# A change to a kernel

A Trainium2 kernel in raw Bass. Each change is traced through the code before it is run; then its result is given, and at the end why.

## The inputs

From the reference program:

~~~python
D_MODEL = 1024
BATCH = 1
SEQ = 1024
DEPTH = 1
N_MEM = 256
EPS = 1e-6
NEG_INF = -1e30
Q_BLOCK = 128
MLA_HEADS = 8
MLA_NOPE = 64
MLA_ROPE = 32
MLA_V = 64
MLA_Q_RANK = 256
MLA_KV_RANK = 128
ROPE_THETA = 10000.0
NSA_HEADS = 8
NSA_KV_GROUPS = 2
NSA_HD = 64
CMP_LEN = 32
CMP_STRIDE = 16
CMP_HIDDEN = 128
SLC_LEN = 64
SLC_TOPK = 16
WIN = 512
FORCE_SCORE = 1e9
REL_BUCKETS = 32
REL_MAX_EXACT = 16
REL_MAX_DIST = 512
MEM_HEADS = 4
MEM_HD = 64
N_EXPERTS = 32
TOP_K = 4
D_FF = 1024
SWIGLU_LIMIT = 7.0
SWIGLU_ALPHA = 1.702
MOE_BLOCK = 128
D_MIX = MLA_HEADS * MLA_V + NSA_HEADS * NSA_HD
IN_SPLIT_SIZES = (MLA_Q_RANK, MLA_KV_RANK, MLA_ROPE, NSA_HEADS * NSA_HD) + (NSA_KV_GROUPS * NSA_HD,) * 6 + (3 * NSA_HEADS,)
IN_COLS = sum(IN_SPLIT_SIZES)
kernel_name = "hymba_mla_nsa_t5bias_memxattn_gptoss_moe"
~~~

The reference program's inputs, by name, type and shape:

~~~text
x: float32 [1, 1024, 1024]
mem: float32 [1, 256, 1024]
g_attn_norm: float32 [1, 1024]
w_in: float32 [1, 1024, 1720]
g_cq: float32 [1, 256]
w_uq: float32 [1, 256, 768]
g_ckv: float32 [1, 128]
w_ukv: float32 [1, 128, 1024]
g_q_mla: float32 [1, 96]
g_k_mla: float32 [1, 96]
cmp_k_pos: float32 [1, 32, 64]
cmp_k_w1: float32 [1, 32, 64, 128]
cmp_k_w2: float32 [1, 128, 64]
cmp_v_pos: float32 [1, 32, 64]
cmp_v_w1: float32 [1, 32, 64, 128]
cmp_v_w2: float32 [1, 128, 64]
g_q_nsa: float32 [1, 64]
g_k_nsa: float32 [1, 64]
rel_table: float32 [32, 8]
g_out_mla: float32 [1, 512]
g_out_nsa: float32 [1, 512]
w_out: float32 [1, 1024, 1024]
g_mem_norm: float32 [1, 1024]
g_mem_src: float32 [1, 1024]
w_mq: float32 [1, 1024, 256]
w_mkv: float32 [1, 1024, 512]
g_mq: float32 [1, 64]
g_mk: float32 [1, 64]
w_mo: float32 [1, 256, 1024]
g_moe_norm: float32 [1, 1024]
router_w: float32 [1, 1024, 32]
router_b: float32 [1, 32]
w_gate_up: float32 [1, 32, 1024, 2048]
b_gate_up: float32 [1, 32, 2048]
w_down: float32 [1, 32, 1024, 1024]
b_down: float32 [1, 32, 1024]
~~~

## The kernel

This version passes the check below. Parts that the changes do not touch are left out, as marked.

~~~python
from contextlib import ExitStack
import numpy as np
import concourse.bass as bass
from concourse import mybir
F32 = mybir.dt.float32
U32 = mybir.dt.uint32
I32 = mybir.dt.int32
ALU = mybir.AluOpType
ACT = mybir.ActivationFunctionType
AX = mybir.AxisListType
P = 128
D = 1024
S = 1024
NT = S // P
KD = D // P
EPS = 1e-6
NEG = -1e30
HM, NOPE, ROPE, VD = 8, 64, 32, 64
QK = NOPE + ROPE
QR, KVR = 256, 128
HN, G, HD = 8, 2, 64
# ... lines 22 to 26 left out
N_MEM, MH, MHD = 256, 4, 64
NE, TOPK, FF = 32, 4, 1024
LIMIT, ALPHA = 7.0, 1.702
# ... lines 30 to 34 left out
PASS = 256
NPASS = NE + (S * TOPK - NE) // PASS
NOBODY = 1 << 20
CAP = S
CREDIT = 16
# ... lines 40 to 43 left out
    def __init__(self, eng, sem, turn=0, per=0):
        self.eng, self.sem, self.base, self.per, self.n = eng, sem, turn * per, per, 0
# ... lines 46 to 51 left out
def bcast(ap, shape):
    return ap.to_broadcast(shape)
def hold(eng, sem):
    eng.sem_inc(sem)
# ... lines 56 to 58 left out
    e.sb = lambda n, s, d=F32: ctx.enter_context(nc.sbuf_tensor(n, s, d))
    e.sems, e.plain_sems = [], []
    def sem(name):
        e.sems.append(nc.alloc_semaphore(name=name))
        return e.sems[-1]
# ... lines 64 to 71 left out
    e.sem = sem
    e.ps = ctx.enter_context(nc.psum_tensor("ps" + str(nc.next_id()), [P, 8, 512], F32))
# ... lines 74 to 76 left out
        sb, sem, ps = add_tools(nc, e, ctx)
# ... lines 78 to 82 left out
        s_in, s_tab, s_rows, s_rowsum = sem("u_in"), sem("u_table"), sem("u_rows"), sem("u_row_done")
        s_out = sem("u_rev_stored")
# ... lines 85 to 118 left out
        sb, sem, ps = add_tools(nc, e, ctx)
# ... lines 120 to 124 left out
        ident = sb("ident_a", [P, P])
# ... lines 126 to 396 left out
def stage_compress(nc, e):
    with ExitStack() as ctx:
        sb, sem, ps = add_tools(nc, e, ctx)
        ident = sb("ident_c", [P, P])
# ... lines 401 to 414 left out
        s_in, s_ps, s_dv, s_act, s_out = (sem("c_" + n) for n in ("in", "pe", "dve", "act", "stored"))
        with nc.Block() as block:
# ... lines 417 to 465 left out
            def _(dve):
                n = [0]
                def step(ins):
                    ins.then_inc(s_dv, 1)
                    n[0] += 1
                    dve.wait_ge(s_dv, CREDIT + n[0])
# ... lines 472 to 491 left out
def stage_attend(nc, e):
# ... lines 493 to 507 left out
    with ExitStack() as ctx:
        sb, sem, ps = add_tools(nc, e, ctx)
        plain = e.dma_sem
        ident = sb("ident_t", [P, P])
# ... lines 512 to 528 left out
        s_s, s_m, s_p, s_o, s_y, s_dch = (plain("t_" + n) for n in ("scores", "max", "probs", "out", "y", "dve_chain"))
# ... lines 530 to 549 left out
        with nc.Block() as block:
            @block.gpsimd
            def _(pool):
                pool.memset(sc[:, :, :, :], 0.0).then_inc(s_set, 1)
            @block.sync
            def _(sp):
# ... lines 556 to 563 left out
                def load_nsa(hp):
                    k, g = hp % 2, hp // 2
                    sp.dma_start(qn[:, k, :], e.d_qn_flat[2 * hp:2 * hp + 2].rearrange("h d n -> (h d) n")).then_inc(s_ln[k], 16)
                    for h in range(2):
                        half = slice(h * HD, (h + 1) * HD)
# ... lines 569 to 600 left out
            def _(pe):
                def scores(u):
# ... lines 603 to 609 left out
                    for piece, c0, w in pieces(u):
                        if piece >= 2:
                            pe.wait_ge(s_m, 2 * (piece - 1))
                        for h in range(2):
                            half = slice(h * HD, (h + 1) * HD)
                            out = ps[:, 2 * (piece % 2) + h, 0:w]
                            cols = slice(lo + c0, lo + c0 + w)
                            rows = slice(q * P, (q + 1) * P)
# ... lines 618 to 624 left out
                def turn(u, g):
# ... lines 626 to 633 left out
                def values(u):
# ... lines 635 to 641 left out
                    for n, t in enumerate(ts):
                        for h in range(2):
                            out = ps[h * VD:(h + 1) * VD, 6 + u % 2, 0:P]
                            cols = slice(n * P, (n + 1) * P)
# ... lines 646 to 680 left out
            def _(act):
# ... lines 682 to 708 left out
            def _(dve):
                n = [0]
                def step(ins):
                    ins.then_inc(s_dch, 1)
                    n[0] += 1
                    dve.wait_ge(s_dch, n[0])
# ... lines 715 to 773 left out
def stage_memory(nc, e):
    with ExitStack() as ctx:
        sb, sem, ps = add_tools(nc, e, ctx)
        MT = N_MEM // P
        ident = sb("ident_m", [P, P])
# ... lines 779 to 784 left out
        kk = sb("kk", [P, MH, MHD])
        none = sb("none", [P, 2 * NE * CAP // P], U32)
        s_in, s_pe, s_act, s_dv, s_z, s_k = (sem("m_" + n) for n in ("in", "pe", "act", "dve", "rows_unused", "key"))
        with nc.Block() as block:
            @block.sync
            def _(sp):
# ... lines 791 to 799 left out
            def _(pool):
# ... lines 801 to 803 left out
            def _(act):
# ... lines 805 to 813 left out
            def _(dve):
                n = [0]
                def step(ins):
                    ins.then_inc(s_dv, 1)
                    n[0] += 1
                    dve.wait_ge(s_dv, CREDIT + n[0])
# ... lines 820 to 844 left out
            def _(pe):
# ... lines 846 to 859 left out
def stage_mix(nc, e):
    with ExitStack() as ctx:
        sb, sem, ps = add_tools(nc, e, ctx)
        NX = NT
        ident, before, ones = sb("ident_x", [P, P]), sb("before", [P, P]), sb("ones", [P, P])
# ... lines 865 to 885 left out
        s_y, s_x = [sem(f"x_y{i}") for i in range(2)], [sem(f"x_x{i}") for i in range(NX)]
        s_h3st = [sem(f"x_h3_stored{i}") for i in range(2)]
        s_sc, s_dv, s_ak = e.dma_sem("x_scattered"), sem("x_dve"), sem("x_act")
# ... lines 889 to 895 left out
        with nc.Block() as block:
            @block.sync
            def _(sp):
# ... lines 899 to 931 left out
            def _(pool):
# ... lines 933 to 943 left out
            def _(act):
                n = [0]
                def step(ins):
                    ins.then_inc(s_ak, 1)
                    n[0] += 1
                    act.wait_ge(s_ak, C + n[0])
# ... lines 950 to 980 left out
            def _(dve):
                n = [0]
                def step(ins):
                    ins.then_inc(s_dv, 1)
                    n[0] += 1
                    dve.wait_ge(s_dv, C + n[0])
                def wait(name, k, per=1):
                    dve.wait_ge(m[name], C + per * (k + 1))
                def halves(ap):
                    return ap.rearrange("p (c n) -> p c n", c=2)
                def turned(dst, src, gain):
                    d4 = dst.rearrange("p (c n) d -> p c n d", c=2)
                    s4 = src.rearrange("p c (n d) -> p c n d", d=P)
                    if gain is None:
                        return dve.tensor_copy(d4, s4)
                    return dve.tensor_tensor(d4, s4, bcast(gain.rearrange("p (c n) -> p c n", c=2).unsqueeze(3), [P, 2, 4, P]), ALU.mult)
# ... lines 997 to 1093 left out
            def _(pe):
                def wait(name, k, per=1):
                    if k is not None and k >= 0:
                        pe.wait_ge(m[name], C + per * (min(k, NT - 1) + 1))
                def turn(src, bank):
# ... lines 1099 to 1106 left out
                for t in range(NT + DEEP - 1):
# ... lines 1108 to 1112 left out
                    if b is not None:
# ... lines 1114 to 1117 left out
                        project(h2T, w_mq, slice(0, MH * MHD), 6).then_inc(m["q"], 1)
                    if d is not None:
                        wait("h3", d)
                        wait("p", t - 2, MH)
                        turn(h3[:, d % 2, :], 4).then_inc(m["h3T"], 1)
# ... lines 1123 to 1129 left out
                    if d is not None:
                        wait("h3Td", d)
                        wait("gmT", d - 1)
                        project(h3T, rw, slice(0, NE), 7).then_inc(m["lg"], 1)
# ... lines 1134 to 1145 left out
                    if a is not None:
                        project(yT, w_out, slice(512, 1024), 3).then_inc(m["o1"], 1)
# ... lines 1148 to 1154 left out
                    if d is not None:
# ... lines 1156 to 1158 left out
                        pe.transpose(ps[0:NE, 7, 2 * NE:2 * NE + P], gm[:, :], ident[:, :]).then_inc(m["rk"], 1)
# ... lines 1160 to 1179 left out
                    if c is not None:
# ... lines 1181 to 1183 left out
                        project(oT, w_mo, slice(512, 1024), 1, n=2).then_inc(m["mo"], 1)
                    if a is not None:
                        wait("h2", a)
                        wait("x3", t - 3)
                        turn(h2[:, :], 2).then_inc(m["h2T"], 1)
def stage_plan(nc, e):
    with ExitStack() as ctx:
# ... lines 1191 to 1198 stand in the diff
            def _(pool):
                give_credit(pool, e.sems)
            @block.sync
# ... lines 1202 to 1209 stand in the diff
            @block.vector
            def _(dve):
                n = [0]
                def step(ins):
                    ins.then_inc(s_dv, 1)
# ... lines 1215 to 1221 stand in the diff
                for k in range(1, CAP // PASS):
                    step(dve.tensor_scalar(a[:, :], cnt[:, :], float(k * PASS), None, ALU.is_gt))
                    step(dve.tensor_tensor(npas[:, :], npas[:, :], a[:, :], ALU.add))
                step(dve.tensor_tensor_scan(ends[:, :], ones[:, :], npas[:, :], 0.0, ALU.mult, ALU.add))
# ... lines 1226 to 1233 left out
                step(dve.tensor_reduce(r[:, 3:4], a[:, :], AX.X, ALU.add))
                step(dve.tensor_tensor(r[:, 6:7], r[:, 3:4], r[:, 2:3], ALU.subtract))
                step(dve.tensor_scalar(r[:, 6:7], r[:, 6:7], 0.0, None, ALU.max))
# ... lines 1237 to 1243 stand in the diff
        NCH = 4
        JD = FF // P
        CF = FF // NCH
        FULL, HALF, QUARTER = P, P // 2, P // 4
        ident = sb("ident_e", [P, P])
        wg = sb("wg", [P, NCH, KD, 512])
        wd = sb("wd", [P, NCH, 2, D])
        src, dst = sb("src", [P, 2, 2], U32), sb("dst", [P, 2, 2], U32)
# ... lines 1252 to 1258 stand in the diff
            ("ident", "source_rows", "target_rows", "rowsT", "rowsT_copied", "rows_set"))
# ... lines 1260 to 1287 stand in the diff
                return
            half = len(sizes) // 2
            with eng.If(n > sizes[half - 1]):
# ... lines 1291 to 1317 stand in the diff
                sp.dma_start(ident[:, :], e.c_ident).then_inc(s_id, 16)
                with sp.Fori(0, NPASS) as i:
                    n = rows_left(sp, i)
                    ex = expert(sp, i)
# ... lines 1322 to 1336 stand in the diff
                sp.wait_ge(s_all, NPASS)
                for t in range(NT):
                    if t >= NCH:
                        sp.wait_ge(s_free, t - NCH + 1)
                    sp.dma_start(wg[:, t % NCH, :, :].rearrange("p a b -> p (a b)"),
                                 e.d_ys[t * P * TOPK:(t + 1) * P * TOPK, :].rearrange("(p k) n -> p (k n)", k=TOPK)).then_inc(s_yr[t % NCH], 16)
            @block.gpsimd
            def _(pool):
                give_credit(pool, e.sems)
                def gather(i):
# ... lines 1347 to 1350 left out
                    for b in range(2):
                        pool.indirect_dma_start(out=xg[:, b, :], out_offset=None, in_=e.d_h3, bounds_check=S - 1, oob_is_err=False,
                                                in_offset=bass.IndirectOffsetOnAxis(ap=src[:, b, 0:1], axis=0)).then_inc(s_x, 16)
# ... lines 1354 to 1356 left out
                with pool.Fori(0, NPASS) as i:
                    n = rows_left(pool, i)
                    with pool.If(n > 0):
# ... lines 1360 to 1362 left out
                        pool.wait_ge(s_y, CREDIT + 2 * i + 2)
                        hold(pool, e.pool_passed)
                        for b in range(2):
                            pool.indirect_dma_start(out=e.d_ys, out_offset=bass.IndirectOffsetOnAxis(ap=dst[:, b, 1:2], axis=0),
                                                    in_=ys[:, b, :], in_offset=None, bounds_check=S * TOPK - 1, oob_is_err=False).then_inc(s_st, 16)
                        pool.wait_ge(s_st, 32 * i + 32)
                        pool.sem_inc(s_sd)
                        pool.sem_inc(s_all)
            @block.scalar
# ... lines 1372 to 1391 stand in the diff
                            act.wait_ge(s_x, 32 * i + 32)
                            hold(act, e.act_passed)
                            sources(i + 1, first_slot(act, i + 1))
                            act.wait_ge(s_sd, CREDIT + i)
                            hold(act, e.act_passed)
# ... lines 1397 to 1416 stand in the diff
                act.wait_ge(s_out, 16 * NT)
            @block.vector
            def _(dve):
                dve.memset(aT[:, :, :], 0.0).then_inc(s_xset, 1)
                dve.memset(ys[:, :, :], 0.0).then_inc(s_xset, 1)
                dve.wait_ge(s_xset, CREDIT + 3)
                with dve.Fori(0, NPASS) as i:
                    n = rows_left(dve, i)
                    with dve.If(n > 0):
# ... lines 1426 to 1446 stand in the diff
                                wait(s_u)
# ... lines 1448 to 1470 stand in the diff
                    for k in range(TOPK):
                        if TOPK * t + k:
                            dve.wait_ge(s_sum, TOPK * t + k)
                        dve.scalar_tensor_tensor(e.x3[:, t, :], yr[:, k, :], e.g4[:, t, k:k + 1], e.x3[:, t, :], ALU.mult, ALU.add).then_inc(s_sum, 1)
                    dve.wait_ge(s_sum, TOPK * t + TOPK)
                    dve.sem_inc(s_free)
            @block.tensor
            def _(pe):
                def turn_rows(i, nb, busy=None):
                    pe.wait_ge(s_x, 32 * i + 32)
# ... lines 1481 to 1573 stand in the diff
        e.d_qm, e.d_km, e.d_vm = d("d_qm", [HM, QK, S]), d("d_km", [HM, QK, S]), d("d_vm", [HM, S, VD])
        e.d_qn_flat = d("d_qn", [HN, HD, S])
        e.d_qn = [e.d_qn_flat[p::2] for p in range(2)]
        e.d_kn, e.d_cn = d("d_kn", [2, G * HD, S]), d("d_cn", [2, G * HD, S])
        e.d_vn = [d("d_vs", [G, S, HD]), d("d_vw", [G, S, HD])]
# ... lines 1579 to 1585 stand in the diff
        stage_setup(nc, e)
        stage_memory(nc, e)
# ... lines 1588 to 1594 left out
def shape_constants():
# ... lines 1596 to 1602 left out
    half = ROPE // 2
# ... lines 1604 to 1606 left out
    return {
# ... lines 1608 to 1616 left out
        "c_post2": f([QK ** -0.5] * HM + [1.0] * HM),
        "c_cvalid": f((np.arange(P) >= CMP_LEN - 1)[:, None]),
# ... lines 1619 to 1624 stand in the diff
    import concourse.bacc as bacc
    from concourse.bass_utils import run_bass_kernel_spmd as run
# ... lines 1627 to 1629 left out
    dram = {name: nc.dram_tensor("in_" + name, a.shape, mybir.dt.from_np(a.dtype), kind="ExternalInput").ap()
# ... lines 1631 to 1633 left out
    e.g_ckv, e.w_ukv, e.g_q_mla, e.g_k_mla, e.cmp_k_pos, e.cmp_k_w1 = (dram[n] for n in 'g_ckv w_ukv g_q_mla g_k_mla cmp_k_pos cmp_k_w1'.split())
    e.cmp_k_w2, e.cmp_v_pos, e.cmp_v_w1, e.cmp_v_w2, e.g_q_nsa, e.g_k_nsa = (dram[n] for n in 'cmp_k_w2 cmp_v_pos cmp_v_w1 cmp_v_w2 g_q_nsa g_k_nsa'.split())
    e.rel_table, e.g_out_mla, e.g_out_nsa, e.w_out, e.g_mem_norm, e.g_mem_src = (dram[n] for n in 'rel_table g_out_mla g_out_nsa w_out g_mem_norm g_mem_src'.split())
    e.w_mq, e.w_mkv, e.g_mq, e.g_mk, e.w_mo, e.g_moe_norm = (dram[n] for n in 'w_mq w_mkv g_mq g_mk w_mo g_moe_norm'.split())
# ... lines 1638 to 1644 stand in the diff
    return r.results[0]["out_0"]
~~~

## The check

Each version is built for the chip and then run in the instruction-level simulator with its race detector on. The run must end, and the outputs must be finite and agree with the reference within bounds. A version can fail by a data race, a semaphore race, a deadlock, NaN or inf, wrong values, a read of memory that it has not written, or a refusal by the build. The simulator fills memory that was never written with NaN and refuses most reads of bytes that still belong to an earlier tile. The race detector takes semaphore waits and drains, with what follows from them, as order. Queue order serves between TensorE's matmuls and transposes, except in the row-tile case below; on another engine it does not order a compute instruction's write after an earlier compute instruction's read, whatever the distance. It also counts as data races, when nothing orders them, two engines on one PSUM bank and 32-partition quadrant, reads included; two matmuls from different row tiles of one tiling mode into one bank and quadrant; and two Pool instructions in which different Q7 cores both read or both write the same 16 partitions, the cores being counted from each operand's start partition. A wait on an engine's compute instruction covers its earlier compute instructions. Most reads of SBUF or PSUM bytes last written under another tensor's name are refused, padding included.

## Change 1, to the kernel above

~~~diff
--- before.py
+++ after.py
@@ -1191,8 +1191,9 @@
         sb, sem, ps = add_tools(nc, e, ctx)
         iota, pidx, ones = sb("iota_p", [P, NE]), sb("pidx", [P, 1]), sb("ones_p", [P, NE])
         a, npas, ends, done, eq = (sb(n, [P, NE]) for n in ("a", "npas", "ends", "donep", "eq"))
-        r = sb("r", [P, 8])
-        plan = sb("plan_f", [P, 4], I32)
+        r = sb("r", [P, 12])
+        steps, over = sb("steps", [P, 4, 7]), sb("over", [P, 3, 7])
+        plan = sb("plan_f", [P, 8], I32)
         s_in, s_dv, s_out = sem("p_in"), sem("p_dve"), sem("p_out")
         with nc.Block() as block:
             @block.gpsimd
@@ -1202,8 +1203,9 @@
             def _(sp):
                 sp.dma_start(iota[:, :], e.c_iota.partition_broadcast(P)).then_inc(s_in, 16)
                 sp.dma_start(pidx[:, :], e.c_pidx).then_inc(s_in, 16)
-                sp.wait_ge(s_dv, CREDIT + 25)
-                sp.dma_start(e.d_plan.rearrange("(p n) -> p n", n=4), plan[:, :]).then_inc(s_out, 16)
+                sp.dma_start(steps[:, :, :], e.c_steps.partition_broadcast(P)).then_inc(s_in, 16)
+                sp.wait_ge(s_dv, CREDIT + 28)
+                sp.dma_start(e.d_plan.rearrange("(p n) -> p n", n=8), plan[:, :]).then_inc(s_out, 16)
                 sp.wait_ge(s_out, CREDIT + 16)
                 sp.dma_start(e.plan[:, :], e.d_plan.rearrange("(o n) -> o n", o=1)).then_inc(s_out, 16)
                 sp.wait_ge(s_out, CREDIT + 32)
@@ -1215,7 +1217,7 @@
                     n[0] += 1
                     dve.wait_ge(s_dv, CREDIT + n[0])
                 cnt = e.cnt
-                dve.wait_ge(s_in, CREDIT + 32)
+                dve.wait_ge(s_in, CREDIT + 48)
                 step(dve.memset(ones[:, :], 1.0))
                 step(dve.memset(r[:, :], 0.0))
                 step(dve.tensor_scalar(npas[:, :], cnt[:, :], 0.0, None, ALU.is_gt))
@@ -1237,7 +1239,10 @@
                 step(dve.tensor_scalar(r[:, 4:5], r[:, 0:1], float(NE - 1), None, ALU.min))
                 step(dve.scalar_tensor_tensor(r[:, 5:6], r[:, 4:5], float(CAP), r[:, 2:3], ALU.mult, ALU.add))
                 step(dve.tensor_scalar(r[:, 5:6], r[:, 5:6], float(NE * CAP - PASS), None, ALU.min))
-                step(dve.tensor_copy(plan[:, :], r[:, 4:8]))
+                step(dve.tensor_scalar(over[:, 0, :], steps[:, 0, :], r[:, 6:7], None, ALU.is_lt))
+                step(dve.tensor_tensor(steps[:, 1:4, :], steps[:, 1:4, :], bcast(over[:, 0:1, :], [P, 3, 7]), ALU.mult))
+                step(dve.tensor_reduce(r[:, 7:10], steps[:, 1:4, :], AX.X, ALU.add))
+                step(dve.tensor_copy(plan[:, :], r[:, 4:12]))
 def stage_experts(nc, e):
     with ExitStack() as ctx:
         sb, sem, ps = add_tools(nc, e, ctx)
@@ -1252,7 +1257,7 @@
         xg, xT = sb("xg", [P, 2, D]), sb("xT_e", [P, KD, PASS])
         bias = sb("bias", [P, 2 * FF])
         gu, gg, ss, uu, vv = sb("gu", [P, 2 * CF]), sb("gg", [P, CF]), sb("ss", [P, CF]), sb("uu", [P, CF]), sb("vv", [P, CF])
-        aa = sb("aa", [P, 2, CF])
+        aa = sb("aa", [P, 7, CF])
         aT = sb("aT", [P, JD, PASS])
         ys = sb("ys_e", [P, 2, D])
         s_id, s_src, s_dst, s_xT, s_xTc, s_xset = (sem("e_" + n) for n in
@@ -1260,28 +1265,26 @@
         s_x, s_st = e.dma_sem("e_rows"), e.dma_sem("e_stored")
         s_wg = [sem(f"e_wg{c}") for c in range(NCH)]
         s_wd = [sem(f"e_wd{c}") for c in range(NCH)]
-        s_bias, s_gu, s_rd, s_g, s_u, s_v, s_sig, s_a, s_aT, s_aTc = (sem("e_" + n) for n in
-            ("bias", "gate_up", "gate_up_read", "gate", "up", "product", "sigmoid", "act", "actT", "actT_copied"))
-        s_down, s_y, s_sd = (sem("e_" + n) for n in ("down", "y", "scatter_done"))
+        s_bias, s_g, s_u, s_v, s_sig = (sem("e_" + n) for n in ("bias", "gate", "up", "product", "sigmoid"))
+        s_gu, s_rd, s_a, s_aT, s_aTc = ({k: sem(f"e_{n}_{k}") for k in "qghf"} for n in ("gate_up", "gate_up_read", "act", "actT", "actT_copied"))
+        s_down = [sem(f"e_down{b}") for b in range(2)]
+        s_y, s_sd = sem("e_y"), sem("e_scatter_done")
         s_all = e.dma_sem("e_all_scattered")
         s_yr, s_sum, s_free, s_out = [e.dma_sem(f"f_in{b}") for b in range(NCH)], e.dma_sem("f_sum"), e.dma_sem("f_read"), e.dma_sem("f_stored")
         U = 8
-        W = 16
-        F0 = [(FULL, c, 0) for c in range(NCH)]
-        ARMS = {HALF: [(HALF, 0, 0), (HALF, 1, 0)],
-                HALF + QUARTER: [(QUARTER, 0, HALF), (HALF, 0, 0), (HALF, 1, 0)],
-                FULL: F0,
-                FULL + QUARTER: [(QUARTER, 0, FULL)] + F0,
-                FULL + HALF: [(HALF, 0, FULL), (HALF, 1, FULL)] + F0,
-                2 * FULL: [(FULL, c, b * P) for c in range(NCH) for b in range(2)]}
-        WEIGHTS_USED = {HALF: (8, 8), HALF + QUARTER: (1, 7, 8), FULL: (4, 4, 4, 4), FULL + QUARTER: (1, 3, 4, 4, 4),
-                        FULL + HALF: (1, 1, 2, 4, 4, 4), 2 * FULL: (2,) * 8}
+        SEG = {"q": (P // 4, 192, 1), "g": (P // 2, 192, 2), "h": (P // 2, 128, 2), "f": (P, 0, 4)}
+        BANK = {"q": (1,), "g": (0, 1), "h": (0, 1), "f": (0, 1, 0, 1)}
+        AA = {"q": (4,), "g": (5, 6), "h": (2, 3), "f": (0, 1, 0, 1)}
+        ACT_BANK = {"q": (2,), "g": (2, 4), "h": (3, 7), "f": (6, 7, 6, 7)}
+        ARMS = {64: "h", 96: "qh", 128: "f", 160: "qf", 192: "hf", 224: "qhf", 256: "ghf"}
         def rows_left(eng, i):
-            return eng.value_load(e.plan[0:1, bass.ds(4 * i + 2, 1)], min_val=0, max_val=CAP)
+            return eng.value_load(e.plan[0:1, bass.ds(8 * i + 2, 1)], min_val=0, max_val=CAP)
         def expert(eng, i):
-            return eng.value_load(e.plan[0:1, bass.ds(4 * i, 1)], min_val=0, max_val=NE - 1)
+            return eng.value_load(e.plan[0:1, bass.ds(8 * i, 1)], min_val=0, max_val=NE - 1)
         def first_slot(eng, i):
-            return eng.value_load(e.plan[0:1, bass.ds(4 * i + 1, 1)], min_val=0, max_val=NE * CAP - PASS)
+            return eng.value_load(e.plan[0:1, bass.ds(8 * i + 1, 1)], min_val=0, max_val=NE * CAP - PASS)
+        def flag(eng, i, n):
+            return eng.value_load(e.plan[0:1, bass.ds(8 * i + 3 + n, 1)], min_val=0, max_val=1)
         def by_rows(eng, n, body, sizes=tuple(sorted(ARMS))):
             if len(sizes) == 1:
                 body(sizes[0])
@@ -1291,27 +1294,14 @@
                 by_rows(eng, n, body, sizes[half:])
             with eng.Else():
                 by_rows(eng, n, body, sizes[:half])
-        def by_blocks(eng, n, body):
-            with eng.If(n > P):
-                with eng.If(n > P + P // 2):
-                    body((P, P))
-                with eng.Else():
-                    body((P, P // 2))
-            with eng.Else():
-                with eng.If(n > P // 2):
-                    body((P,))
-                with eng.Else():
-                    body((P // 2,))
-        def last(m, arm):
-            return m == len(arm) - 1
-        def count(m, arm):
-            return U - len(arm) + 1 if last(m, arm) else 1
-        def added(m, arm):
-            return U - len(arm) + 1 if m == len(arm) - 2 else 1
-        def turned(m, arm):
-            return m + 1 if m < len(arm) - 2 else U - len(arm) + 1 + m
-        def bank_of(m, arm):
-            return (m + len(arm)) % 2
+        def units(rows):
+            return [(k, j) for k in ARMS[rows] for j in range(SEG[k][2])]
+        def absent(rows):
+            return [k for k in "qghf" if k not in ARMS[rows]]
+        def upto(rows, m):
+            return U if m == len(units(rows)) - 1 else m + 1
+        def count(rows, m):
+            return U - m if m == len(units(rows)) - 1 else 1
         with nc.Block() as block:
             @block.sync
             def _(sp):
@@ -1322,15 +1312,19 @@
                     with sp.If(n > 0):
                         one = bass.ds(ex, 1)
                         for c in range(NCH):
-                            sp.wait_ge(s_gu, CREDIT + W * i + 4 * (c + 1) - W)
+                            sp.wait_ge(s_gu["h"], CREDIT + 2 * i + c // 2 + 1 - 2)
+                            hold(sp, e.sp_passed)
+                            sp.wait_ge(s_gu["f"], CREDIT + 4 * i + c + 1 - 4)
                             hold(sp, e.sp_passed)
                             sp.dma_start(wg[:, c, :, :], e.w_gate_up[0][one, :, c * 512:(c + 1) * 512].rearrange("o (k p) n -> p (o k) n", p=P)).then_inc(s_wg[c], 16)
-                        sp.wait_ge(s_rd, CREDIT + U * i)
-                        hold(sp, e.sp_passed)
+                        for k in "qghf":
+                            sp.wait_ge(s_rd[k], CREDIT + SEG[k][2] * i)
+                            hold(sp, e.sp_passed)
                         sp.dma_start(bias[:, :], e.b_gate_up[0][one, :].rearrange("o n -> (o n)").partition_broadcast(P)).then_inc(s_bias, 16)
                         for c in range(NCH):
-                            sp.wait_ge(s_down, CREDIT + NCH * i + c + 1 - NCH)
-                            hold(sp, e.sp_passed)
+                            for b in range(2):
+                                sp.wait_ge(s_down[b], CREDIT + NCH * i + c + 1 - NCH)
+                                hold(sp, e.sp_passed)
                             sp.dma_start(wd[:, c, :, :], e.w_down[0][one, c * 256:(c + 1) * 256, :].rearrange("o (p k) n -> p (o k) n", p=P)).then_inc(s_wd[c], 16)
                     with sp.Else():
                         sp.sem_inc(s_all)
@@ -1372,20 +1366,34 @@
             def _(act):
                 def sources(i, slot):
                     act.dma_start(src[:, :, :], e.d_tok[bass.ds(slot, PASS), :].rearrange("(b p) o -> p b o", p=P)).then_inc(s_src, 16)
-                def copy_rows(i, w):
+                def copy_rows(i, moves):
                     for k in range(4):
                         act.wait_ge(s_xT, CREDIT + 4 * i + k + 1)
-                        act.wait_ge(s_gu, CREDIT + W * i)
-                        act.activation(xT[:, 2 * k:2 * k + 2, 0:w], ps[:, 7 - k % 2, :].rearrange("p (k n) -> p k n", k=2)[:, :, 0:w], ACT.Copy).then_inc(s_xTc, 1)
-                def copy_act(i, m, arm):
-                    kind, c, t0 = arm[m]
-                    act.wait_ge(s_aT, CREDIT + U * i + turned(m, arm))
+                        for s in "hf":
+                            act.wait_ge(s_gu[s], CREDIT + SEG[s][2] * i)
+                        for at, to, w in moves:
+                            cp = act.activation(xT[:, 2 * k:2 * k + 2, to:to + w], ps[:, 7 - k % 2, :].rearrange("p (k n) -> p k n", k=2)[:, :, at:at + w], ACT.Copy)
+                        cp.then_inc(s_xTc, 1)
+                def next_rows(i, n):
+                    with act.If(n > P):
+                        with act.If(n > P + P // 4):
+                            copy_rows(i, [(0, 0, PASS)])
+                        with act.Else():
+                            copy_rows(i, [(0, 0, P), (P, 192, P // 4)])
+                    with act.Else():
+                        with act.If(n > 3 * P // 4):
+                            copy_rows(i, [(0, 0, P)])
+                        with act.Else():
+                            copy_rows(i, [(0, P, 3 * P // 4)])
+                def copy_act(i, k, j):
+                    kind, t0, per = SEG[k]
+                    act.wait_ge(s_aT[k], CREDIT + per * i + j + 1)
                     groups = P // kind
-                    out = aT[:, 2 * c * groups:2 * (c + 1) * groups, t0:t0 + kind].rearrange("p (g f) n -> p f g n", f=2)
-                    act.activation(out, ps[:, 6 + bank_of(m, arm), 0:2 * P].rearrange("p (f g n) -> p f g n", f=2, n=kind), ACT.Copy).then_inc(s_aTc, added(m, arm))
+                    out = aT[:, 2 * j * groups:2 * (j + 1) * groups, t0:t0 + kind].rearrange("p (g f) n -> p f g n", f=2)
+                    act.activation(out, ps[:, ACT_BANK[k][j], 0:2 * P].rearrange("p (f g n) -> p f g n", f=2, n=kind), ACT.Copy).then_inc(s_aTc[k], 1)
                 with nc.allow_non_contiguous_dma("row numbers"):
                     sources(0, first_slot(act, 0))
-                    copy_rows(0, PASS)
+                    next_rows(0, rows_left(act, 0))
                     with act.Fori(0, NPASS) as i:
                         n, after = rows_left(act, i), rows_left(act, i + 1)
                         with act.If(n > 0):
@@ -1397,20 +1405,24 @@
                             slot = first_slot(act, i)
                             act.dma_start(dst[:, :, :], e.d_tok[bass.ds(slot, PASS), :].rearrange("(b p) o -> p b o", p=P)).then_inc(s_dst, 16)
                             def sigmoids(rows):
-                                arm = ARMS[rows]
-                                for m in range(len(arm)):
-                                    act.wait_ge(s_g, CREDIT + U * i + (U if last(m, arm) else m + 1))
-                                    act.activation(ss[:, :], gg[:, :], ACT.Sigmoid, scale=ALPHA).then_inc(s_sig, count(m, arm))
-                                    if m:
-                                        copy_act(i, m - 1, arm)
+                                for k in absent(rows):
+                                    act.sem_inc(s_aTc[k], SEG[k][2])
+                                for m, (k, j) in enumerate(units(rows)):
+                                    act.wait_ge(s_g, CREDIT + U * i + upto(rows, m))
+                                    act.activation(ss[:, :], gg[:, :], ACT.Sigmoid, scale=ALPHA).then_inc(s_sig, count(rows, m))
+                                    if k == "f" and j:
+                                        copy_act(i, "f", j - 1)
+                                for k, j in (("q", 0), ("g", 0), ("g", 1), ("h", 0)):
+                                    if k in ARMS[rows]:
+                                        copy_act(i, k, j)
                             by_rows(act, n, sigmoids)
-                            with act.If(after > P):
-                                copy_rows(i + 1, PASS)
-                            with act.Else():
-                                copy_rows(i + 1, P)
-                            def last_copy(rows):
-                                copy_act(i, len(ARMS[rows]) - 1, ARMS[rows])
-                            by_rows(act, n, last_copy)
+                            next_rows(i + 1, after)
+                            def last_copies(rows):
+                                if "f" in ARMS[rows]:
+                                    copy_act(i, "f", 3)
+                                if "h" in ARMS[rows]:
+                                    copy_act(i, "h", 1)
+                            by_rows(act, n, last_copies)
                 for t in range(NT):
                     act.wait_ge(s_sum, TOPK * t + TOPK)
                     act.dma_start(e.out[0, t * P:(t + 1) * P, :], e.x3[:, t, :]).then_inc(s_out, 16)
@@ -1426,21 +1438,22 @@
                         dve.wait_ge(s_bias, CREDIT + 16 * i + 16)
                         hold(dve, e.dve_passed)
                         def activate(rows):
-                            arm = ARMS[rows]
-                            used = 0
-                            for m, (kind, c, t0) in enumerate(arm):
+                            for k in absent(rows):
+                                dve.sem_inc(s_rd[k], SEG[k][2])
+                                dve.sem_inc(s_a[k], SEG[k][2])
+                            for m, (k, j) in enumerate(units(rows)):
                                 def wait(s):
-                                    dve.wait_ge(s, CREDIT + U * i + (U if last(m, arm) else m + 1))
-                                add = count(m, arm)
-                                used += WEIGHTS_USED[rows][m]
+                                    dve.wait_ge(s, CREDIT + U * i + upto(rows, m))
+                                add = count(rows, m)
+                                kind, t0, per = SEG[k]
                                 groups = P // kind
-                                dve.wait_ge(s_gu, CREDIT + W * i + used)
+                                dve.wait_ge(s_gu[k], CREDIT + per * i + j + 1)
                                 for g in range(groups):
                                     part = slice(g * kind, (g + 1) * kind)
-                                    cols = slice((c * groups + g) * 512, (c * groups + g + 1) * 512)
-                                    read = dve.tensor_tensor(gu[part, :], ps[part, bank_of(m, arm), :], bias[part, cols], ALU.add)
-                                read.then_inc(s_rd, add)
-                                wait(s_rd)
+                                    cols = slice((j * groups + g) * 512, (j * groups + g + 1) * 512)
+                                    read = dve.tensor_tensor(gu[part, :], ps[part, BANK[k][j], :], bias[part, cols], ALU.add)
+                                read.then_inc(s_rd[k], 1)
+                                dve.wait_ge(s_rd[k], CREDIT + per * i + j + 1)
                                 dve.tensor_scalar(gg[:, :], gu[:, 0::2], LIMIT, None, ALU.min).then_inc(s_g, add)
                                 dve.tensor_scalar(uu[:, :], gu[:, 1::2], LIMIT, -LIMIT, ALU.min, ALU.max).then_inc(s_u, add)
                                 wait(s_g)
@@ -1448,23 +1461,27 @@
                                 dve.scalar_tensor_tensor(vv[:, :], uu[:, :], 1.0, gg[:, :], ALU.add, ALU.mult).then_inc(s_v, add)
                                 wait(s_v)
                                 wait(s_sig)
-                                dve.tensor_tensor(aa[:, bank_of(m, arm), :], vv[:, :], ss[:, :], ALU.mult).then_inc(s_a, add)
-                                if not last(m, arm):
-                                    wait(s_a)
+                                dve.tensor_tensor(aa[:, AA[k][j], :], vv[:, :], ss[:, :], ALU.mult).then_inc(s_a[k], 1)
+                                if m < len(units(rows)) - 1:
+                                    dve.wait_ge(s_a[k], CREDIT + per * i + j + 1)
                         by_rows(dve, n, activate)
+                        def take(b, bank, add, halves=False):
+                            if halves:
+                                for h in range(2):
+                                    done = dve.tensor_copy(ys[0:P // 2, b, h * 512:(h + 1) * 512], ps[h * P // 2:(h + 1) * P // 2, bank, :])
+                            else:
+                                done = dve.tensor_copy(ys[:, b, :].rearrange("p (c n) -> p c n", c=2), ps[:, bank:bank + 2, :])
+                            done.then_inc(s_y, add)
                         def evict(rows):
                             dve.wait_ge(s_sd, CREDIT + i)
-                            dve.wait_ge(s_down, CREDIT + NCH * i + NCH)
-                            for b, r in enumerate(rows):
-                                if r == P and len(rows) == 2:
-                                    dve.tensor_copy(ys[:, b, :].rearrange("p (c n) -> p c n", c=2), ps[:, 2 + 2 * b:4 + 2 * b, :]).then_inc(s_y, 1)
-                                else:
-                                    halves = [ps[0:r, 2 + 2 * b, :], ps[r:2 * r, 2 + 2 * b, :] if r < P else ps[:, 3 + 2 * b, :]]
-                                    for h in range(2):
-                                        done = dve.tensor_copy(ys[0:r, b, h * 512:(h + 1) * 512], halves[h])
-                                        if len(rows) == 1 or h == 1:
-                                            done.then_inc(s_y, 1)
-                        by_blocks(dve, n, evict)
+                            first = "f" in ARMS[rows]
+                            if first:
+                                dve.wait_ge(s_down[0], CREDIT + NCH * i + NCH)
+                                take(0, 2, 1 if len(ARMS[rows]) > 1 else 2)
+                            if ARMS[rows] != "f":
+                                dve.wait_ge(s_down[1], CREDIT + NCH * i + NCH)
+                                take(int(first), 4, 1 if first else 2, halves=rows in (64, 160, 192))
+                        by_rows(dve, n, evict)
                 for t in range(NT):
                     yr = wg[:, t % NCH, :, :].rearrange("p (k c) n -> p k (c n)", k=TOPK)
                     dve.wait_ge(s_yr[t % NCH], 16 * (t // NCH + 1))
@@ -1481,93 +1498,143 @@
                     for k in range(4):
                         pe.wait_ge(s_xTc, CREDIT + 4 * i + max(k - 1, 0))
                         if k == 1 and busy is not None:
-                            pe.wait_ge(s_aTc, busy)
+                            pe.wait_ge(s_aTc["f"], busy)
                         for kk in range(2):
                             for b in range(nb):
                                 c = 2 * k + kk
                                 mm = pe.transpose(ps[:, 7 - k % 2, kk * PASS + b * P:kk * PASS + (b + 1) * P], xg[:, b, c * P:(c + 1) * P], ident[:, :])
                         mm.then_inc(s_xT, 1)
-                def turn_act(bank):
+                def turn_act(k, j):
                     for f in range(2):
-                        mm = pe.transpose(ps[:, 6 + bank, f * P:(f + 1) * P], aa[:, bank, f::2], ident[:, :])
-                    return mm
+                        mm = pe.transpose(ps[:, ACT_BANK[k][j], f * P:(f + 1) * P], aa[:, AA[k][j], f::2], ident[:, :])
+                    mm.then_inc(s_aT[k], 1)
                 pe.wait_ge(s_id, CREDIT + 16)
                 turn_rows(0, 2)
                 with pe.Fori(0, NPASS) as i:
                     n, after = rows_left(pe, i), rows_left(pe, i + 1)
                     with pe.If(n > 0):
                         pe.wait_ge(s_xTc, CREDIT + 4 * i + 4)
-                        pe.wait_ge(s_rd, CREDIT + U * i)
                         hold(pe, e.pe_passed)
-                        def gate_up(rows):
-                            arm = ARMS[rows]
-                            loaded = 0
-                            for m, (kind, c, t0) in enumerate(arm):
-                                groups = P // kind
-                                while loaded < (c + 1) * groups:
-                                    pe.wait_ge(s_wg[loaded], CREDIT + 16 * i + 16)
-                                    loaded += 1
-                                if m >= 2:
-                                    pe.wait_ge(s_rd, CREDIT + U * i + m - 1)
-                                for k in range(KD):
-                                    for g in range(groups):
-                                        mm = pe.matmul(ps[g * kind:(g + 1) * kind, bank_of(m, arm), :], xT[:, k, t0:t0 + kind], wg[:, c * groups + g, k, :],
-                                                       start=(k == 0), stop=(k == KD - 1))
-                                mm.then_inc(s_gu, WEIGHTS_USED[rows][m])
-                                if m:
-                                    pe.wait_ge(s_a, CREDIT + U * i + m)
-                                    if m >= 3:
-                                        pe.wait_ge(s_aTc, CREDIT + U * i + m - 2)
-                                    turn_act(bank_of(m - 1, arm)).then_inc(s_aT, added(m - 1, arm))
-                            pe.wait_ge(s_aTc, CREDIT + U * i + len(arm) - 2)
-                            hold(pe, e.pe_passed)
-                        by_rows(pe, n, gate_up)
-                        with pe.If(after > P):
-                            turn_rows(i + 1, 2, CREDIT + U * i + U - 1)
+                        hasq, hasg, hash_ = (flag(pe, i, f) for f in range(3))
+                        def loaded(c):
+                            pe.wait_ge(s_wg[c], CREDIT + 16 * i + 16)
+                        def unit(k, j):
+                            kind, t0, per = SEG[k]
+                            groups = P // kind
+                            for c in range(j * groups, (j + 1) * groups):
+                                loaded(c)
+                            for kk in range(KD):
+                                for g in range(groups):
+                                    mm = pe.matmul(ps[g * kind:(g + 1) * kind, BANK[k][j], :], xT[:, kk, t0:t0 + kind], wg[:, j * groups + g, kk, :],
+                                                   start=(kk == 0), stop=(kk == KD - 1))
+                            mm.then_inc(s_gu[k], 1)
+                        def none(k):
+                            pe.sem_inc(s_gu[k], SEG[k][2])
+                            pe.sem_inc(s_aT[k], SEG[k][2])
+                        with pe.If(hasq > 0):
+                            unit("q", 0)
                         with pe.Else():
-                            turn_rows(i + 1, 1, CREDIT + U * i + U - 1)
-                        pe.wait_ge(s_aTc, CREDIT + U * i + U - 1)
+                            none("q")
+                        with pe.If(hasg > 0):
+                            unit("g", 0)
+                            unit("g", 1)
+                        with pe.Else():
+                            none("g")
+                        with pe.If(hash_ > 0):
+                            pe.wait_ge(s_rd["g"], CREDIT + 2 * i + 1)
+                            unit("h", 0)
+                            pe.wait_ge(s_rd["g"], CREDIT + 2 * i + 2)
+                            pe.wait_ge(s_rd["q"], CREDIT + i + 1)
+                            unit("h", 1)
+                        with pe.Else():
+                            none("h")
+                        with pe.If(n > 3 * P // 4):
+                            for j in range(4):
+                                if j == 0:
+                                    pe.wait_ge(s_rd["h"], CREDIT + 2 * i + 1)
+                                elif j == 1:
+                                    pe.wait_ge(s_rd["h"], CREDIT + 2 * i + 2)
+                                    pe.wait_ge(s_rd["q"], CREDIT + i + 1)
+                                else:
+                                    pe.wait_ge(s_rd["f"], CREDIT + 4 * i + j - 1)
+                                unit("f", j)
+                                if j:
+                                    pe.wait_ge(s_a["f"], CREDIT + 4 * i + j)
+                                    if j == 3:
+                                        pe.wait_ge(s_aTc["f"], CREDIT + 4 * i + 1)
+                                    turn_act("f", j - 1)
+                        with pe.Else():
+                            none("f")
                         pe.wait_ge(s_y, CREDIT + 2 * i)
                         hold(pe, e.pe_passed)
-                        def down(rows):
-                            def whole(b, c):
+                        with pe.If(hasq > 0):
+                            pe.wait_ge(s_a["q"], CREDIT + i + 1)
+                            turn_act("q", 0)
+                        with pe.If(hasg > 0):
+                            for j in range(2):
+                                pe.wait_ge(s_a["g"], CREDIT + 2 * i + j + 1)
+                                turn_act("g", j)
+                        with pe.If(hash_ > 0):
+                            pe.wait_ge(s_a["h"], CREDIT + 2 * i + 1)
+                            turn_act("h", 0)
+                        pe.wait_ge(s_aTc["f"], CREDIT + 4 * i + 2)
+                        hold(pe, e.pe_passed)
+                        with pe.If(after > P):
+                            turn_rows(i + 1, 2, CREDIT + 4 * i + 3)
+                        with pe.Else():
+                            turn_rows(i + 1, 1, CREDIT + 4 * i + 3)
+                        pe.wait_ge(s_aTc["f"], CREDIT + 4 * i + 3)
+                        hold(pe, e.pe_passed)
+                        for k, have in (("q", 1), ("g", 2), ("h", 1)):
+                            pe.wait_ge(s_aTc[k], CREDIT + SEG[k][2] * i + have)
+                            hold(pe, e.pe_passed)
+                        def last_turn(k, j):
+                            pe.wait_ge(s_a[k], CREDIT + SEG[k][2] * i + SEG[k][2])
+                            pe.wait_ge(s_xTc, CREDIT + 4 * i + 4 + 3)
+                            turn_act(k, j)
+                            pe.wait_ge(s_aTc[k], CREDIT + SEG[k][2] * i + SEG[k][2])
+                        def whole(b, turn):
+                            for c in range(NCH):
+                                pe.wait_ge(s_wd[c], CREDIT + 16 * i + 16)
+                                if c == 2:
+                                    last_turn(*turn)
                                 for h in range(2):
                                     for j in (2 * c, 2 * c + 1):
                                         mm = pe.matmul(ps[:, 2 + 2 * b + h, :], aT[:, j, b * P:(b + 1) * P], wd[:, c, j % 2, h * 512:(h + 1) * 512],
                                                        start=(j == 0), stop=(j == JD - 1))
-                                return mm
-                            def half(b, c):
-                                r = P // 2
+                                mm.then_inc(s_down[b], 1)
+                        def half(t0, turn):
+                            r = P // 2
+                            for c in range(NCH):
+                                pe.wait_ge(s_wd[c], CREDIT + 16 * i + 16)
+                                if c == 2 and turn:
+                                    last_turn(*turn)
                                 for j in (2 * c, 2 * c + 1):
                                     for h in range(2):
-                                        mm = pe.matmul(ps[h * r:(h + 1) * r, 2 + 2 * b, :], aT[:, j, b * P:b * P + r], wd[:, c, j % 2, h * 512:(h + 1) * 512],
+                                        mm = pe.matmul(ps[h * r:(h + 1) * r, 4, :], aT[:, j, t0:t0 + r], wd[:, c, j % 2, h * 512:(h + 1) * 512],
                                                        start=(j == 0), stop=(j == JD - 1))
-                                return mm
-                            for c in range(NCH):
-                                pe.wait_ge(s_wd[c], CREDIT + 16 * i + 16)
-                                if c == 2:
-                                    pe.wait_ge(s_a, CREDIT + U * i + U)
-                                    pe.wait_ge(s_xTc, CREDIT + 4 * i + 4 + 3)
-                                    turn_act(1).then_inc(s_aT, 1)
-                                    pe.wait_ge(s_aTc, CREDIT + U * i + U)
-                                for b, r in enumerate(rows):
-                                    if r == P:
-                                        mm = whole(b, c)
-                                    elif b == 0:
-                                        mm = half(b, c)
-                                if rows[-1] == P or len(rows) == 1:
-                                    mm.then_inc(s_down, 1)
-                            if rows == (P, P // 2):
-                                for c in range(NCH):
-                                    half(1, c).then_inc(s_down, 1)
-                        by_blocks(pe, n, down)
+                                mm.then_inc(s_down[1], 1)
+                        with pe.If(n > 3 * P // 4):
+                            whole(0, ("f", 3))
+                        with pe.Else():
+                            pe.sem_inc(s_down[0], NCH)
+                        with pe.If(hash_ > 0):
+                            with pe.If(hasq + hasg > 0):
+                                whole(1, ("h", 1))
+                            with pe.Else():
+                                half(128, ("h", 1))
+                        with pe.Else():
+                            with pe.If(hasq > 0):
+                                half(192, None)
+                            with pe.Else():
+                                pe.sem_inc(s_down[1], NCH)
 def program(nc, e):
     with ExitStack() as ctx:
         keep = lambda n, s, d=F32: ctx.enter_context(nc.sbuf_tensor(n, s, d))
         e.kTm = keep("kTm", [P, 2, N_MEM])
         e.vmem = keep("vmem", [P, N_MEM // P, MH, MHD])
         e.cnt = keep("cnt", [P, NE])
-        e.plan = keep("plan", [1, 4 * P], I32)
+        e.plan = keep("plan", [1, 8 * P], I32)
         e.pe_passed = e.act_passed = e.dve_passed = e.pool_passed = e.sp_passed = ctx.enter_context(nc.semaphore("passed"))
         d = lambda n, s, t=F32: nc.dram_tensor(n, s, t, kind="Internal").ap()
         e.d_rev = d("d_rev", [2, HN + 1, REV])
@@ -1579,7 +1646,7 @@
         e.d_gt = d("d_gt", [S, HN * 3])
         e.d_ck, e.d_cv = d("d_ck", [G, HD, NCMP]), d("d_cv", [G, NCMP, HD])
         e.d_y, e.d_h3 = d("d_y", [S, D]), d("d_h3", [S, D])
-        e.d_tok, e.d_ys, e.d_plan = d("d_tok", [NE * CAP, 2], U32), d("d_ys", [S * TOPK, D]), d("d_plan", [4 * P], I32)
+        e.d_tok, e.d_ys, e.d_plan = d("d_tok", [NE * CAP, 2], U32), d("d_ys", [S * TOPK, D]), d("d_plan", [8 * P], I32)
         e.d_bias = d("d_bias", [2 * (HN + 1), P, REV])
         e.rev_copied = ctx.enter_context(nc.semaphore("rev_copied"))
         e.bias_rows = lambda k, h, c0, w: bass.AP(e.d_bias.tensor, (k * (HN + 1) + h) * P * REV + c0 + P - 1, [[REV - 1, P], [1, w]])
@@ -1619,6 +1686,7 @@
         "c_iota": f(np.arange(NE)),
         "c_ebase": f(np.arange(NE) * CAP),
         "c_pidx": f(np.arange(P)[:, None]),
+        "c_steps": f([[-1, 64, 96, 128, 160, 192, 224], [0, 1, -1, 1, -1, 1, -1], [0, 0, 0, 0, 0, 0, 1], [1, 0, -1, 0, 1, 0, 0]]),
         "c_tok": np.stack([np.repeat(np.arange(S), TOPK), np.arange(S * TOPK)], 1).reshape(S, TOPK, 2).astype(np.uint32),
     }
 def kernel(**inputs):
@@ -1638,7 +1706,7 @@
     e.router_w, e.router_b, e.w_gate_up, e.b_gate_up, e.w_down, e.b_down = (dram[n] for n in 'router_w router_b w_gate_up b_gate_up w_down b_down'.split())
     e.c_onehot, e.c_negrow, e.c_negwin, e.c_ident, e.c_before = (dram[n] for n in 'c_onehot c_negrow c_negwin c_ident c_before'.split())
     e.c_ones, e.c_trig, e.c_inv_d, e.c_post, e.c_post2, e.c_cvalid = (dram[n] for n in 'c_ones c_trig c_inv_d c_post c_post2 c_cvalid'.split())
-    e.c_iota, e.c_ebase, e.c_pidx, e.c_tok = (dram[n] for n in 'c_iota c_ebase c_pidx c_tok'.split())
+    e.c_iota, e.c_ebase, e.c_pidx, e.c_tok, e.c_steps = (dram[n] for n in 'c_iota c_ebase c_pidx c_tok c_steps'.split())
     e.out = nc.dram_tensor("out_0", (1, S, D), F32, kind="ExternalOutput").ap()
     program(nc, e)
     r = run(nc, [{"in_" + name: a for name, a in arrays.items()}], core_ids=[0])
~~~

### Trace

1. The hunks in order.
- stage_plan: `r` grows to 12 columns, `plan` to 8; `steps` and `over` are new; a third DMA counts on `s_in`; three more DVE steps.
- Expert allocations: `aa` has 7 slots; `s_gu`, `s_rd`, `s_a`, `s_aT`, `s_aTc` become four semaphores each (q, g, h, f); `s_down` becomes two; new SEG, BANK, AA, ACT_BANK, ARMS tables; plan stride 8; `flag`.
- Helpers `units`, `absent`, `upto`, `count` replace the arm helpers.
- SP: waits before `wg`, `bias`, `wd` loads.
- ACT: `copy_rows` moves, `next_rows`, `copy_act`, `sigmoids`, `last_copies`.
- DVE: `activate`, `take`, `evict`.
- PE: units, turns, down products.
- Sizes of `e.plan` and `d_plan`; constant `c_steps`.

2. Plan values. `over[:, 0, :]` is `steps[:, 0, :] is_lt r[:, 6:7]`. n=50 passes only -1: q0 g0 h1. n=80 passes -1, 64: q1 g0 h1. n=100: q 0, h 0. n=150: q1, h0. n=180: q0, h1. n=200: q1, h1. n=250 or more: q 1-1+1-1+1-1=0, g1, h 1-1+1=1. These match ARMS h, qh, f, qf, hf, qhf, ghf. Sums land in `r[:, 7:10]`, and the copy from `r[:, 4:12]` puts them at plan columns 3, 4, 5, which `flag` reads at `8 * i + 3 + n`. Columns 10 and 11 come from the memset of `r`. Every product and sum is waited for in `step`.

3. Plan counts. Three steps join 25, giving 28, the SP wait. Three input DMAs give 48, so all are complete before `steps` is read. The row `over[:, 0:1, :]` is the only part of `over` read. NPASS is 32+15=47; the read for i+1=47 ends before column 384 of 1024.

4. Do the moves in xT match SEG? n above 160 copies 256 columns straight: f at 0, h at 128, q or g at 192. n 129..160 copies 0..127 and moves row 128..159 to 192, where q reads 32 columns. n 97..128 fills f. n up to 96 moves 96 columns to 128, giving h rows 0..63 and q rows 64..95 at 192. Turns cover one block when `after` is at most 128, and no move then reads column 128 or above. All match.

5. May ACT overwrite xT while q or g still reads? `copy_rows` waits only on h and f. Every arm holds h or f, and PE issues q, g, h, f in that order; matmuls complete in order, as the Trainium skill's TensorE page states. An absent kind is credited by the sequencer, but the present last kind carries the completion. The same argument protects `wg`: chunk c waits for h number c//2 and f number c, and q or g precede both.

6. Gate/up banks. The old wait on `s_rd` at the pass start is gone. Pass i writes bank 1 for q, 0 and 1 for g. DVE's last read in pass i-1 precedes its last `s_a`, and each pass ends in `last_turn` with f 3 or h 1, waiting on `s_a` in full. Closed. Within ghf: h0 into bank 0 waits g read 1; h1 into bank 1 waits g read 2 and q; f0 waits h read 1; f1 waits h read 2 and q; f2 and f3 wait f reads 1 and 2. In qf, f0 uses bank 0, untouched by q, and f1 waits for q's read. When a kind is absent DVE adds its count, so no wait starves.

7. Turn banks. f uses 6, 7, 6, 7. f0 into 6 follows `s_xTc` 4i+4. f2 into 6 waits for copy 1. `turn_rows` into 7 waits for copy 2, and into 6 for `busy`, copy 3. `last_turn` into 7 waits for `s_xTc` 4i+7, copies k=0,1,2; k=3 lives in bank 6, so bank 7 is free. In hf, f3 is turned into 7 and its copy waited before h1 enters 7. q in 2, g in 2 and 4, h0 in 3 start after `s_y` 2i, the prior eviction; q and g exclude each other. The loop over q, g, h waits for their copies before down writes banks 2 to 5.

8. aa and aT. f2 rewrites slot 0 after `s_gu["f"]` 4i+3, whose matmul follows the turn of f0; f3 likewise follows f1's turn. q, g, h have own slots. aT: f0..f2, q, g, h0 copies are waited before down; h1 fills j 4..7 and f3 j 6..7, both turned at c=2 before j=4 is read. For q, aT columns 224..255 hold the memset zeros or older values; these give only surplus rows. The next pass's copies follow a PE turn issued after the older down matmuls.

9. Down and eviction. h: half(128) to bank 4 halves, `take(0,4,2,halves)`. qh: whole(1), banks 4 and 5, block 0 with q at partitions 64..95. f: whole(0), banks 2,3, count 2. qf: half(192), 160 in the halves list. hf: half(128), 192 in the list. qhf and ghf: whole(1). `s_y` gains 2 in each. PE column halves sit in different quadrants of bank 4. DVE may read 2:4 while PE writes 4:6: different banks. Both `s_down` values gain 4 every pass.

10. Can sequencer increments overtake in-flight ones on the same semaphore? PE: `s_gu` is behind `s_a`, `s_aT` behind `s_aTc`, `s_down` behind `s_y`, all waited earlier. DVE: `s_rd` is waited per unit; the last `s_a` is behind `s_down` in `evict`. ACT: the final `s_aTc` of h or f is behind down, y and the scatter, and ACT waits `s_sd` CREDIT+i with a hold before `sigmoids`. Closed.

11. Deadlock walk for qhf, 7 units. Last `count` is 8-6=2, `upto` 8. ACT: sigmoids q, h0, h1, f0, then f1 with copy f0, f2 with copy f1, f3 with copy f2, then q, h0. PE turns f0 after unit f1 and f2 after unit f3, needing `s_a` 3 and copy 1; both exist without later PE work. PE turns q and h0, then next rows; ACT serves them, then f3, h1. For h alone, f waits are met by ACT's credit of 4. At after=0, one block is still turned and the 96-column move serves it. No cycle.

12. Space. Expert buffers: 64+32+8+8+8+2+4+7+8+8 KiB plus 0.5, near 150; `x3` adds 32, smaller keeps about 8. Below 208 KiB. Semaphores grow by 16 in this stage; how earlier stages release theirs is in omitted lines. q outputs start at partitions 0, 32, 64, 96 and operands stay legal.

13. No fault follows from the printed lines. The riskiest access is h1's turn into bank 7 beside next-row copies and f3; `s_xTc` 4i+7 and the full `s_aTc["f"]` wait close it. The remaining doubt is builder resources such as registers or semaphores, so the forecast is a pass.

Verdict before the run: it passes the check (chance of passing: 86 in 100).

### Result

The version passed the check. It also gave the right result on a Trainium2 chip.

## Why change 1 passed

A near version read memory that it had not written, or went out of bounds:

~~~text
RuntimeError: Attempt to read data for psum tensor ps11278 (id: 8) accessed memory that's potentially conflicting with
  - ps9093 (line 73, 
~~~

From that version to this one:

~~~diff
--- before.py
+++ after.py
@@ -1193,5 +1193,5 @@
         a, npas, ends, done, eq = (sb(n, [P, NE]) for n in ("a", "npas", "ends", "donep", "eq"))
         r = sb("r", [P, 12])
-        steps, over = sb("steps", [P, 4, 6]), sb("over", [P, 3, 6])
+        steps, over = sb("steps", [P, 4, 7]), sb("over", [P, 3, 7])
         plan = sb("plan_f", [P, 8], I32)
         s_in, s_dv, s_out = sem("p_in"), sem("p_dve"), sem("p_out")
@@ -1241,5 +1241,5 @@
                 step(dve.tensor_scalar(r[:, 5:6], r[:, 5:6], float(NE * CAP - PASS), None, ALU.min))
                 step(dve.tensor_scalar(over[:, 0, :], steps[:, 0, :], r[:, 6:7], None, ALU.is_lt))
-                step(dve.tensor_tensor(steps[:, 1:4, :], steps[:, 1:4, :], bcast(over[:, 0:1, :], [P, 3, 6]), ALU.mult))
+                step(dve.tensor_tensor(steps[:, 1:4, :], steps[:, 1:4, :], bcast(over[:, 0:1, :], [P, 3, 7]), ALU.mult))
                 step(dve.tensor_reduce(r[:, 7:10], steps[:, 1:4, :], AX.X, ALU.add))
                 step(dve.tensor_copy(plan[:, :], r[:, 4:12]))
@@ -1687,5 +1687,5 @@
         "c_ebase": f(np.arange(NE) * CAP),
         "c_pidx": f(np.arange(P)[:, None]),
-        "c_steps": f([[64, 96, 128, 160, 192, 224], [1, -1, 1, -1, 1, -1], [0, 0, 0, 0, 0, 1], [0, -1, 0, 1, 0, 0]]),
+        "c_steps": f([[-1, 64, 96, 128, 160, 192, 224], [0, 1, -1, 1, -1, 1, -1], [0, 0, 0, 0, 0, 0, 1], [1, 0, -1, 0, 1, 0, 0]]),
         "c_tok": np.stack([np.repeat(np.arange(S), TOPK), np.arange(S * TOPK)], 1).reshape(S, TOPK, 2).astype(np.uint32),
     }
~~~

The easiest break is that PE and DVE choose the work in two ways. PE tests flags (`with pe.If(hash_ > 0):`), while DVE branches on `n` through `by_rows`. They agree only if the flags reproduce `ARMS`.

In this version the third flag row, `[1, 0, -1, 0, 1, 0, 0]`, starts from threshold -1, which every count exceeds. It gives h = 1 up to 96 rows, 0 from 97 to 160, and 1 above, as `ARMS` has it.

The near version had no base term. Its row `[0, -1, 0, 1, 0, 0]` sums to 0, 0, -1, -1, 0, 0, 0 over the seven row classes, never above 0. PE therefore always took `none("h")`, whose `pe.sem_inc` releases DVE without a matmul. DVE still read `ps[part, BANK[k][j], :]` for h, and `take` read banks 4 and 5.

The message says that a read of `ps11278` met bytes conflicting with `ps9093`, an earlier tensor's name. That fits a bank this stage had not written. Which of these reads came first is not printed; the h gate/up read is likely. The rule is the check's own: most reads of SBUF or PSUM bytes last written under another tensor's name are refused. The matching sums come from the code.

The trace in hindsight. The forecast was right. Step 2 decided it: it summed the flag columns for seven counts and matched each to its arm, the exact relation the near version broke. The simulator pass settles the doubts in steps 12 and 13 about semaphores, whose release is in left-out lines, and builder resources. The separate chip run gave the right result; other inputs are not run.

To carry over. When one engine branches on a computed flag and another on the raw count, evaluate the flag table for every size class, the smallest included, and compare it with the other engine's arms, because a skipped arm's semaphore credit can release reads of PSUM that nothing wrote.
